# A change to a kernel

A Trainium2 kernel in raw Bass. Each change is traced through the code before it is run; then its result is given, and at the end why.

## The inputs

From the reference program:

~~~python
D_MODEL = 1024
BATCH = 1
SEQ = 1024
DEPTH = 2
CHUNK = 64
N_META = 16
S5_WIDTH = D_MODEL // 2
S5_GROUP = 16
S5_GROUPS = S5_WIDTH // S5_GROUP
S5_STATE = 64
S5_DT_MIN = 1e-3
S5_DT_MAX = 1e-1
DA_HEADS = 4
DA_HEAD_DIM = 64
DA_WIDTH = DA_HEADS * 2 * DA_HEAD_DIM
Q_BLOCK = 128
D_RNN = 1280
LRU_BLOCKS = 10
LRU_BLOCK_W = D_RNN // LRU_BLOCKS
CONV_WIDTH = 4
LRU_C = 8.0
N_GROUPS = 4
EXPERTS_PER_GROUP = 8
N_EXPERTS = N_GROUPS * EXPERTS_PER_GROUP
TOP_K_FINE = 2
D_EXPERT = 512
EXPERT_BLOCK = 128
ALPHA = (2 * DEPTH) ** 0.25
BETA = (8 * DEPTH) ** -0.25
LN_EPS = 1e-5
NEG_INF = -1e30
kernel_name = "hybrid_s5_diffattn_rglru_hmoe_block"
F32 = jnp.float32
~~~

The reference program's inputs, by name, type and shape:

~~~text
x: float32 [1, 1024, 1024]
meta: float32 [16, 1024]
l0_ln1_g: float32 [1024]
l0_ln1_b: float32 [1024]
l0_w_in: float32 [1024, 2048]
l0_s5_lambda_re: float32 [32, 64]
l0_s5_lambda_im: float32 [32, 64]
l0_s5_log_dt: float32 [32]
l0_s5_b_re: float32 [32, 64, 16]
l0_s5_b_im: float32 [32, 64, 16]
l0_s5_c_re: float32 [32, 16, 64]
l0_s5_c_im: float32 [32, 16, 64]
l0_s5_d: float32 [512]
l0_s5_w_glu: float32 [512, 512]
l0_s5_b_glu: float32 [512]
l0_da_lq1: float32 [64]
l0_da_lk1: float32 [64]
l0_da_lq2: float32 [64]
l0_da_lk2: float32 [64]
l0_da_subln_g: float32 [128]
l0_w_out: float32 [1024, 1024]
l0_ln2_g: float32 [1024]
l0_ln2_b: float32 [1024]
l0_moe_w_coarse: float32 [1024, 4]
l0_moe_b_coarse: float32 [4]
l0_moe_w_fine: float32 [4, 1024, 8]
l0_moe_b_fine: float32 [4, 8]
l0_moe_w_gate: float32 [32, 1024, 512]
l0_moe_w_up: float32 [32, 1024, 512]
l0_moe_w_down: float32 [32, 512, 1024]
l1_ln1_g: float32 [1024]
l1_ln1_b: float32 [1024]
l1_w_in: float32 [1024, 2560]
l1_conv_w: float32 [4, 1280]
l1_conv_b: float32 [1280]
l1_lru_w_a: float32 [10, 128, 128]
l1_lru_b_a: float32 [1280]
l1_lru_w_x: float32 [10, 128, 128]
l1_lru_b_x: float32 [1280]
l1_lru_lambda: float32 [1280]
l1_w_out: float32 [1280, 1024]
l1_ln2_g: float32 [1024]
l1_ln2_b: float32 [1024]
l1_moe_w_coarse: float32 [1024, 4]
l1_moe_b_coarse: float32 [4]
l1_moe_w_fine: float32 [4, 1024, 8]
l1_moe_b_fine: float32 [4, 8]
l1_moe_w_gate: float32 [32, 1024, 512]
l1_moe_w_up: float32 [32, 1024, 512]
l1_moe_w_down: float32 [32, 512, 1024]
~~~

## The kernel

This version passes the check below. Parts that the changes do not touch are left out, as marked.

~~~python
from contextlib import ExitStack
import numpy as np
import concourse.bass as bass
from concourse import mybir
P = 128
F32 = mybir.dt.float32
I32 = mybir.dt.int32
U32 = mybir.dt.uint32
ALU = mybir.AluOpType
ACT = mybir.ActivationFunctionType
AX_X = mybir.AxisListType.X
ds = bass.ds
D = 1024
KD = D // P
N_META = 16
SEQ = 1024
T = N_META + SEQ
TILES = [(0, N_META)] + [(N_META + P * i, P) for i in range(SEQ // P)]
NT = len(TILES)
DEPTH = 2
ALPHA = (2 * DEPTH) ** 0.25
LN_EPS = 1e-5
# ... lines 23 to 25 left out
HEADS = 4
HEAD_DIM = 64
LAM_INIT = 0.2
NEG = -1e30
LEAP = 4
STEPS = T // LEAP
# ... lines 32 to 35 left out
NE = GROUPS * PER_GROUP
# ... lines 37 to 43 left out
class Place:
    def __init__(self, nc, start):
        self.nc, self.at = nc, start
    def __call__(self, name, shape, dt=F32):
        self.at = (self.at + 31) // 32 * 32
        t = self.nc.alloc_sbuf_tensor_at(name, [P] + shape, dt, offset=self.at)
        self.at += int(np.prod(shape)) * 4
        assert self.at <= self.nc.sbuf_usable_end, (name, self.at)
        return t
class Order:
    def __init__(self, eng, sem):
        self.eng, self.sem, self.base, self.k = eng, sem, 0, 0
    def __call__(self, ins, wait=True):
# ... lines 57 to 68 left out
def bc(ap, n):
    return ap.unsqueeze(2).to_broadcast([ap.shape[0], ap.shape[1], n])
# ... lines 71 to 74 left out
        def _(pool):
            pool.memset(K.ident[:], 0.0).then_inc(made, 1)
            pool.wait_ge(made, 1)
            pool.affine_select(out=K.ident[:], in_=K.ident[:], compare_op=ALU.not_equal, fill=1.0, base=0,
                               pattern=[[-1, P]], channel_multiplier=1).then_inc(made, 1)
            pool.wait_ge(made, 2)
def s5_and_projections(nc, K, A):
    yT, qT, kT, v_rows = K.yT, K.qT, K.kT, K.v_rows
# ... lines 83 to 93 left out
    at = Place(nc, K.free_loop)
    u = at("s5_u", [S5_PAIRS, STEPS])
    loop_at = at.at
    X = [[at(f"s5_x{b}{c}", [4, 2, WIN + 1]) for c in range(2)] for b in range(2)]
# ... lines 98 to 112 left out
    S = lambda n: small[n][:]
# ... lines 114 to 118 left out
    sem = lambda n: K.sem("s5_" + n)
# ... lines 120 to 125 left out
     h_ready, y_ready, y_copied, glu_ready, sig_done, out_done, tokens_ready, dve_order, pool_order) = map(sem, (
        "a_ready", "a_copied", "w_re_ready", "w_im_ready", "w_turned", "w_copied", "dd_ready", "lag_ready", "lag_copied",
        "bu_ready", "bu_used", "g_ready", "h_ready", "y_ready", "y_copied", "glu_ready", "sig_done", "out_done", "tokens_ready", "dve_order",
        "pool_order"))
# ... lines 130 to 150 left out
    by_token = lambda t: t.rearrange("p (c j) -> p j c", j=LEAP)
    with ExitStack() as ctx:
        psum = lambda n: ctx.enter_context(nc.psum_tensor(n, [P, 512], F32))
        pa, py = [psum(f"s5_pa{i}") for i in range(2)], [psum(f"s5_py{i}") for i in range(2)]
        pb_all = ctx.enter_context(nc.psum_tensor("s5_pb", [P, 4, 512], F32))
        pb = [pb_all[:, i, :] for i in range(4)]
        block = ctx.enter_context(nc.Block())
        @block.sync
        def _(sp):
            for i in range(NT):
                src = meta if i == 0 else x[P * (i - 1):P * i, :]
                sp.dma_start(rows_of(i), src).then_inc(x_loaded[i], 16)
            sp.dma_start(ring[1][:], w_in[:, :, 512:1024]).then_inc(w_loaded[1], 16)
            sp.wait_ge(a_ready, N_U)
            sp.dma_start(ring[0][:], w_in[:, :, 1024:1536]).then_inc(w_loaded[2], 16)
            sp.wait_ge(a_ready, N_U + N_QK // 2)
            sp.dma_start(ring[1][:], w_in[:, :, 1536:2048]).then_inc(w_loaded[3], 16)
            sp.wait_ge(a_ready, N_U + N_QK)
            sp.dma_start(w_glu[:, 0:4, :], A["l0_s5_w_glu"].rearrange("(k p) c -> p k c", p=P)).then_inc(w_loaded[4], 16)
# ... lines 170 to 283 left out
        def _(act):
# ... lines 285 to 297 left out
            def turn(i):
                t0, m = TILES[i]
                act.wait_ge(x_turned, i + 1)
                for h in range(2):
                    act.copy(hT[:, 4 * h:4 * h + 4, :, t0 // LEAP:(t0 + m) // LEAP],
                             pb[2 * (i % 2) + h].rearrange("p (k t) -> p k t", k=4)[:, :, 0:m].rearrange("p k (c j) -> p k j c", j=LEAP)).then_inc(hT_copied, 1)
# ... lines 304 to 318 left out
            for c in range(2):
                for two in range(2):
                    rows = slice(64 * two, 64 * two + 64)
                    src = py[c][rows, :].rearrange("p (s two h) -> p s two h", two=2, h=16)[:, :, two, :]
                    act.mul(CA[rows, :, 0, c, 16 * two:16 * two + 16], src, (1.0, -1.0)[c]).then_inc(c_ready, 1)
            for s in range(S5_PAIRS):
                act.wait_ge(a_ready, s + 1)
                act.copy(u[:, s, :], pa[s % 2][:, 0:STEPS]).then_inc(a_copied, 1)
            for q in range(4):
                for c in range(2):
                    act.wait_ge(w_turned, 2 * q + c + 1)
                    act.copy(w_lhs[:, 4 * q:4 * q + 4, c, :], py[c][:].rearrange("p (s m) -> p s m", s=4)).then_inc(w_copied, 1)
            def bu(st):
                pass
            def lags(_):
                act.wait_ge(m_cleared, 1)
                for q in range(4):
                    act.wait_ge(lag_ready, q + 1)
                    lag = py[q % 2][:].rearrange("p (s d h) -> p s d h", s=4, d=LEAP)
                    for r in range(LEAP):
                        rows = slice(32 * r, 32 * r + 32)
                        act.copy(Mt[rows, 4 * q:4 * q + 4, LEAP - 1 - r:LEAP, :], lag[rows, :, 0:r + 1, :]).then_inc(lag_copied, 1)
            def chunk(n):
                f, j = n // LEAP, n % LEAP
                act.wait_ge(a_ready, N_U + n + 1)
                if f >= HEADS:
# ... lines 345 to 351 stand in the diff
                    act.activation(by_token(yT[:, t, :])[:, jo, :], py[jo % 2][:, 0:STEPS], ACT.Gelu_apprx_tanh).then_inc(y_copied, 1)
            def v(i):
                m = TILES[i][1]
                n = N_U + N_QK + i
                if i == 0:
                    act.wait_ge(h_ready, S5_STEPS)
                act.wait_ge(a_ready, n + 1)
                act.copy(v_rows[0:m, i, :], pa[n % 2][0:m, :]).then_inc(a_copied, 1)
            def glu(j):
# ... lines 361 to 363 left out
                for f in range(4):
                    act.wait_ge(glu_ready, 4 * j + f + 1)
                    act.activation(gate[:, f, o:o + c], pb[f][:, 0:c], ACT.Sigmoid, bias=b_glu[:, f:f + 1]).then_inc(sig_done, 1)
            for name, i in schedule():
                {"bu": bu, "lags": lags, "chunk": chunk, "y": y, "v": v, "glu": glu}[name](i)
            act.wait_ge(a_copied, N_U + N_QK + NT)
        @block.vector
        def _(dve):
            do = Order(dve, dve_order)
# ... lines 373 to 432 left out
            for two in range(2):
                rows = slice(64 * two, 64 * two + 64)
# ... lines 435 to 437 left out
            def square(cur, nxt):
                do(tt(msq[:, 0, :], cur[:, 0, :], cur[:, 0, :], ALU.mult), wait=False)
                do(tt(msq[:, 1, :], cur[:, 1, :], cur[:, 1, :], ALU.mult), wait=False)
                do(tt(msq[:, 2, :], cur[:, 0, :], cur[:, 1, :], ALU.mult))
                do(tt(nxt[:, 0, :], msq[:, 0, :], msq[:, 1, :], ALU.subtract), wait=False)
                do(tt(nxt[:, 1, :], msq[:, 2, :], msq[:, 2, :], ALU.add))
# ... lines 444 to 516 left out
        def _(pool):
# ... lines 518 to 531 left out
            for two in range(2):
                rows = slice(64 * two, 64 * two + 64)
                tt(w_state[rows, 1, :, :, 16 * two:16 * two + 16], by_state(g1)[rows], by_state(g2)[rows], ALU.add).then_inc(w_im_ready, 1)
# ... lines 535 to 537 left out
            for half in range(2):
                k0 = 1 + 2 * half
                power = lambda c: Ap[:, k0:k0 + 2, c, :].rearrange("p k s -> p s k").unsqueeze(3).to_broadcast([P, S5_PAIRS, 2, 32])
                out_of = lambda c: CA[:, :, 0, c, :].unsqueeze(2).to_broadcast([P, S5_PAIRS, 2, 32])
                for c, op in ((0, ALU.add), (1, ALU.subtract)):
                    do(tt(by_power(g1), out_of(c), power(0), ALU.mult), wait=False)
                    do(tt(by_power(g2), out_of(1 - c), power(1), ALU.mult))
                    do(tt(CA[:, :, k0:k0 + 2, c, :], by_power(g1), by_power(g2), op))
            pool.sem_inc(ca_ready, 1)
            for st in range(S5_STEPS):
                b, p0 = (st // 2) % 2, 2 * (st % 2)
                G = [X[b][c][:, p0:p0 + 2, :, 0:WIN] for c in range(2)]
                cj, sj = (t[:, 2 * st:2 * st + 2, 0:WIN].unsqueeze(2).to_broadcast([P, 2, 2, WIN]) for t in (cs, sn))
                pool.wait_ge(g_ready, st + 1)
                do(tt(tg[0][:], G[1], sj, ALU.mult), wait=False)
                do(tt(tg[1][:], G[0], sj, ALU.mult))
                do(tt(G[0], G[0], cj, ALU.mult), wait=False)
                do(tt(G[1], G[1], cj, ALU.mult))
                do(tt(G[0], G[0], tg[0][:], ALU.subtract), wait=False)
# ... lines 557 to 596 stand in the diff
            with nc.allow_non_contiguous_dma(reason="small parameters"):
                for i, n in enumerate(("lq1", "lk1", "lq2", "lk2")):
                    sp.dma_start(lq[i][:], A["l0_da_" + n].rearrange("(a d) -> a d", a=1).to_broadcast([P, HEAD_DIM])).then_inc(loaded, 16)
                sp.dma_start(g[:], A["l0_da_subln_g"].rearrange("(p a) -> p a", a=1)).then_inc(loaded, 16)
            load_w_out(sp, K, 0)
        @block.gpsimd
        def _(pool):
            pool.memset(hide[:], 0.0).then_inc(hide_made, 1)
# ... lines 605 to 823 stand in the diff
class Norm:
    def __init__(self, nc, K, name, at):
        self.K, self.nc = K, nc
        self.st, self.mv, self.ve, self.sd = (at(f"{name}_{n}", [w]) for n, w in (
            ("stats", 12), ("mean_var", 2), ("var_eps", 1), ("dev", 1)))
        self.rs, self.nm = at(name + "_rec_dev", [2]), at(name + "_neg_mean", [2])
        self.gain, self.bias = at(name + "_gain", [D]), at(name + "_bias", [D])
        self.var_ready, self.dev_ready, self.scales_ready, self.xn_ready, self.gained, self.h_ready, self.params = (
            K.sem(f"{name}_{n}") for n in ("var_ready", "dev_ready", "scales_ready", "xn_ready", "gained", "h_ready", "params"))
    def load(self, sp, gain, bias):
        for t, src in ((self.gain, gain), (self.bias, bias)):
            sp.dma_start(t[:], src.rearrange("(a d) -> a d", a=1).to_broadcast([P, D])).then_inc(self.params, 16)
    def statistics(self, dve, do, i):
        m = TILES[i][1]
# ... lines 838 to 841 left out
        dve.tensor_scalar(self.ve[0:m, :], self.mv[0:m, 1:2], LN_EPS, None, ALU.add).then_inc(self.var_ready, 1)
    def scales(self, dve, do, i):
        m, b = TILES[i][1], i % 2
# ... lines 845 to 847 left out
        do(dve.reciprocal(self.rs[0:m, b:b + 1], self.sd[0:m, :]))
        dve.tensor_scalar(self.nm[0:m, b:b + 1], self.mv[0:m, 0:1], self.rs[0:m, b:b + 1], -1.0, ALU.mult, ALU.mult).then_inc(self.scales_ready, 1)
# ... lines 850 to 856 left out
        act.activation(z, z, ACT.Identity, scale=self.rs[0:m, b:b + 1], bias=self.nm[0:m, b:b + 1]).then_inc(self.xn_ready, 1)
# ... lines 858 to 875 left out
def load_w_out(sp, K, layer):
    w, loaded = K.w_out[layer], K.w_out_loaded[layer]
# ... lines 878 to 880 left out
def project_and_norm(nc, K, A, layer, slices, at, residual):
    L = f"l{layer}"
# ... lines 883 to 886 left out
    sem = lambda n: K.sem(f"{L}_out_{n}")
    w_out, w_loaded = K.w_out[layer], K.w_out_loaded[layer]
    r_loaded, res_loaded = sem("r_loaded"), [sem("res_loaded0"), sem("res_loaded1")]
    o_ready, z_done, order, turned, hT_ready, lg_ready, lg_done, stored = map(sem, (
        "o_ready", "z_done", "order", "turned", "hT_ready", "lg_ready", "lg_done", "stored"))
    with ExitStack() as ctx:
        po = [[ctx.enter_context(nc.psum_tensor(f"{L}_po{b}{h}", [P, 512], F32)) for h in range(2)] for b in range(2)]
        pt = [ctx.enter_context(nc.psum_tensor(f"{L}_pt{h}", [P, 4, P], F32)) for h in range(2)]
        pl = ctx.enter_context(nc.psum_tensor(f"{L}_pl", [P, 36], F32))
        block = ctx.enter_context(nc.Block())
# ... lines 897 to 916 left out
        def _(pe):
# ... lines 918 to 923 left out
            def turn(i):
                m = TILES[i][1]
                pe.wait_ge(norm.h_ready, i + 1)
                for k in range(KD):
                    last = pe.transpose(pt[k // 4][:, k % 4, 0:m], K.H[0:m, i, P * k:P * k + P], K.ident[0:m, 0:m])
                last.then_inc(turned, 1)
# ... lines 930 to 951 left out
        def _(act):
            for i in range(NT + 1):
                if i >= 1:
                    m = TILES[i - 1][1]
                    act.wait_ge(turned, i)
                    for h in range(2):
                        act.copy(hT[:, 4 * h:4 * h + 4, 0:m], pt[h][:, :, 0:m]).then_inc(hT_ready, 1)
                if i < NT:
                    norm.act(act, i)
# ... lines 961 to 985 left out
        def _(pool):
            for i in range(NT - 1):
                norm.add_bias(pool, i)
HALF = 64
# ... lines 990 to 993 left out
NOVER = 30
NCOL = MAIN + NOVER
MAX_HALVES = T // HALF
NO_ROW = 1.0e6
UNITS, EARLY_UNITS = 8, 6
# ... lines 999 to 1007 left out
        self.big, self.rank, self.column, self.x, self.at = big, rank, column, x, at
# ... lines 1009 to 1018 left out
    seen, last = [], {}
# ... lines 1020 to 1025 left out
        last[it.e] = n
    return items, seen, last
def expert_buffers(nc, K, layer):
    L = f"l{layer}"
    at = Place(nc, K.base)
    E = K.E = Kept(nc)
# ... lines 1032 to 1035 left out
    E.loaded = [nc.alloc_semaphore(f"{L}_unit_loaded{i}") for i in range(UNITS)]
# ... lines 1037 to 1049 left out
def route(nc, K, layer):
    L = f"l{layer}"
    expert_buffers(nc, K, layer)
    at = Place(nc, K.E.free - (UNITS - EARLY_UNITS) * KD * F * 4)
    n = lambda name, shape, dt=F32: at(f"{L}_rt_{name}", shape, dt)
    iota, slots, rev, thr, tok = n("iota", [P]), n("slots", [P]), n("rev", [8]), n("thr", [MAX_HALVES]), n("tok", [NT])
    tri, ones, valid, lower = n("tri", [P]), n("ones", [P]), n("valid", [NT]), n("lower", [1])
    cm, vm, dif, G, v4 = n("cm", [NT]), n("vm", [NT]), n("dif", [NT, 4]), n("G", [NT, 4]), n("v4", [NT, 4])
    pg, f48, sel, v8 = n("pg", [NT]), n("f48", [NT, 4, 8]), n("sel", [NT, 8]), n("v8", [NT, 8])
    top = [n("top1", [NT]), n("top2", [NT])]
# ... lines 1060 to 1066 left out
    sq = n("sq", [NE, NE])
    places = n("places", [2, NT, NE])
    qf, add = n("qf", [NT, NE]), n("add", [NT, NE])
# ... lines 1070 to 1073 left out
    ov = n("ov", [NOVER])
    ind, ind2 = (t[:].rearrange("p i j -> p (i j)")[:, 0:NOVER * NE].rearrange("p (i j) -> p i j", j=NE) for t in (Pm, sq))
    sem = lambda x: K.sem(f"{L}_rt_{x}")
    made, order, exp_in, exp_done, m_ready, cum_ready, r_ready, r_used, tab_ready, ranked = map(sem, (
# ... lines 1078 to 1080 left out
    with nc.psum_tensor(L + "_p_cum", [P, 2, 512], F32) as pc, nc.psum_tensor(L + "_p_tab", [P, 3, NCOL], F32) as ptab, nc.Block() as block:
        @block.sync
        def _(sp):
            sp.wait_ge(ranked, 1)
            for u in range(EARLY_UNITS):
                if u % 3 == 0:
                    e = rank_register(sp, K, u // 3)
                load_unit(sp, K.E, u, e, K.E.loaded[u])
        @block.gpsimd
        def _(pool):
            kw = dict(allow_small_or_imprecise_dtypes=True)
# ... lines 1092 to 1105 left out
        def _(act):
            act.wait_ge(exp_in, 1)
            act.activation(dif[:], dif[:], ACT.Exp).then_inc(exp_done, 1)
            act.wait_ge(exp_in, 2)
            act.activation(e2[:], e2[:], ACT.Exp).then_inc(exp_done, 1)
# ... lines 1111 to 1123 left out
        def _(dve):
# ... lines 1125 to 1197 left out
            by_token = lambda v: v[:].unsqueeze(1).to_broadcast([P, NT, NE])
# ... lines 1199 to 1225 left out
            for h in range(2):
                rows = slice(HALF * h, HALF * h + HALF)
# ... lines 1228 to 1244 left out
def main_experts(nc, K, layer):
    L = f"l{layer}"
    E = K.E
    at = Place(nc, E.free)
    n = lambda name, shape, dt=F32: at(f"{L}_ex_{name}", shape, dt)
    K.ex = ex = {}
# ... lines 1251 to 1263 left out
    sem = lambda x: K.sem(f"{L}_main_{x}")
    pair = lambda x: [sem(x + "0"), sem(x + "1")]
    gathered, scattered = map(pair, ("gathered", "scattered"))
    x_turned, xT_a, xT_v, g_ready, u_ready, silu_done, hid_done, h_turned, hT_ready, ya_ready, yv_ready, y_a, y_v, paced = map(sem, (
        "x_turned", "xT_a", "xT_v", "g_ready", "u_ready", "silu_done", "hid_done", "h_turned", "hT_ready", "ya_ready", "yv_ready",
        "y_a", "y_v", "paced"))
    with ExitStack() as ctx:
        psum = lambda x, s: ctx.enter_context(nc.psum_tensor(f"{L}_main_{x}", s, F32))
        pg, pu, ph = psum("pg", [P, 512]), psum("pu", [P, 512]), psum("ph", [P, 4, P])
        px, py = [psum(f"px{i}", [P, 4, P]) for i in range(2)], [psum(f"py{i}", [P, 512]) for i in range(2)]
        block = ctx.enter_context(nc.Block())
# ... lines 1275 to 1442 left out
def over_experts(nc, K, layer):
    L = f"l{layer}"
# ... lines 1445 to 1448 left out
    sem = lambda x: K.sem(f"{L}_over_{x}")
    pair = lambda x: [sem(x + "0"), sem(x + "1")]
    loaded = [pair(x) for x in ("g_loaded", "u_loaded", "d_loaded")]
    gathered, scattered = map(pair, ("gathered", "scattered"))
    x_turned, xT_a, xT_v, g_ready, u_ready, silu_done, hid_done, h_turned, hT_ready, y_ready, y_a, idx_done, paced, over_done = map(sem, (
        "x_turned", "xT_a", "xT_v", "g_ready", "u_ready", "silu_done", "hid_done", "h_turned", "hT_ready", "y_ready",
        "y_a", "idx_done", "paced", "over_done"))
    with ExitStack() as ctx:
        psum = lambda x, s: ctx.enter_context(nc.psum_tensor(f"{L}_over_{x}", s, F32))
        pg, pu, ph, py = psum("pg", [P, 256]), psum("pu", [P, 256]), psum("ph", [P, 2, P]), psum("py", [P, 512])
        px = [psum(f"px{i}", [P, 4, P]) for i in range(2)]
        block = ctx.enter_context(nc.Block())
# ... lines 1461 to 1477 left out
        def _(sp):
            def step(i, j, par):
                e = sp.value_load(K.over[0:1, ds(j, 1)], min_val=0, max_val=NE - 1)
                if not (isinstance(j, int) and j < 2):
                    sp.wait_ge(y_ready, j - 1)
                for kind in range(3):
                    load_unit(sp, E, 3 * par + kind, e, loaded[kind][par])
            each(sp, step)
# ... lines 1486 to 1534 left out
        def _(act):
            def step(i, j, par):
                act.wait_ge(x_turned, j + 1)
                act.copy(xT[par][:, 0:4, 0:HALF], px[0][:, :, 0:HALF]).then_inc(xT_a, 1)
                act.wait_ge(g_ready, j + 1)
                act.activation(sil[:, 0:256], pg[:], ACT.Silu).then_inc(silu_done, 1)
                act.wait_ge(y_ready, j + 1)
                act.wait_ge(idx_done, 3 * j + 3)
                act.mul(yb[par][:, 0:512], py[:], gc[par][:, 0:1]).then_inc(y_a, 1)
            each(act, step)
        @block.vector
        def _(dve):
            def step(i, j, par):
                dve.wait_ge(x_turned, j + 1)
                dve.tensor_copy(xT[par][:, 4:8, 0:HALF], px[1][:, :, 0:HALF]).then_inc(xT_v, 1)
                dve.wait_ge(u_ready, j + 1)
                dve.wait_ge(silu_done, j + 1)
                dve.tensor_tensor(hid[par][:, 0:256], sil[:, 0:256], pu[:], ALU.mult).then_inc(hid_done, 1)
                dve.wait_ge(h_turned, j + 1)
                dve.tensor_copy(hT[:, 0:2, :], ph[:]).then_inc(hT_ready, 1)
            each(dve, step)
def combine_and_norm(nc, K, A, layer):
    L, lastl = f"l{layer}", layer == DEPTH - 1
    at = Place(nc, K.base)
    K.hT = None if lastl else at("h2T", [KD, T])
# ... lines 1560 to 1562 left out
    sem = lambda n: K.sem(f"{L}_cb_{n}")
    y_loaded = [sem(f"y_loaded{i}") for i in range(YB)]
    y_summed, z_done, order, turned, hT_ready, stored = map(sem, ("y_summed", "z_done", "order", "turned", "hT_ready", "stored"))
    with ExitStack() as ctx:
        pt = [[ctx.enter_context(nc.psum_tensor(f"{L}_cpt{b}{h}", [P, 4, P], F32)) for h in range(2)] for b in range(2)]
        block = ctx.enter_context(nc.Block())
        @block.sync
        def _(sp):
            norm.load(sp, A[L + "_ln2_g"], A[L + "_ln2_b"])
            for i in range(1 if lastl else 0, NT):
                t0, m = TILES[i]
                sp.wait_ge(norm.h_ready, i + 1)
                out = K.out[t0 - N_META:t0 - N_META + m, :] if lastl else K.h2_dram[t0:t0 + m, :]
                sp.dma_start(out, K.H[0:m, i, :]).then_inc(stored, 16)
            sp.wait_ge(stored, 16 * (NT - 1 if lastl else NT))
# ... lines 1578 to 1606 left out
        def _(pe):
            if not lastl:
                for i in range(NT):
                    m = TILES[i][1]
                    pe.wait_ge(norm.h_ready, i + 1)
                    if i >= 2:
                        pe.wait_ge(hT_ready, 2 * (i - 1))
                    for k in range(KD):
                        last = pe.transpose(pt[i % 2][k // 4][:, k % 4, 0:m], K.H[0:m, i, P * k:P * k + P], K.ident[0:m, 0:m])
                    last.then_inc(turned, 1)
# ... lines 1617 to 1637 left out
    at = Place(nc, K.free_hT)
    K.y1T = at("y1T", [NB, T])
    K.free_y1T = at.at
# ... lines 1641 to 1650 left out
    sem = lambda n: K.sem("lru_" + n)
    loaded, w_loaded = sem("loaded"), [sem("w_loaded0"), sem("w_loaded1")]
# ... lines 1653 to 1661 left out
        pa = [ctx.enter_context(nc.psum_tensor(f"lru_pa{i}", [P, 512], F32)) for i in range(2)]
        block = ctx.enter_context(nc.Block())
# ... lines 1664 to 1704 left out
        def _(pe):
            with pe.Fori(0, NB // 2) as i:
                for par in range(2):
                    products(pe, i, 2 * i + par, par)
# ... lines 1709 to 1727 left out
        def _(act):
            for counted in (rec_copied, gelu_done, sig_done):
                act.sem_inc(counted, 1)
            act.wait_ge(z_in, 1)
            act.activation(m1[:], m1[:], ACT.Exp, scale=-1.0).then_inc(z_exp, 1)
            with act.Fori(0, NB // 2) as i:
                for par in range(2):
                    acts(act, 2 * i + par, par)
# ... lines 1736 to 1800 left out
    def sem(self, name):
        self.sems.append(self.nc.alloc_semaphore(name))
        return self.sems[-1]
# ... lines 1804 to 1807 left out
def hybrid_block_kernel(nc, A, out):
    K = Kept(nc)
    K.A = A
    K.out = out.rearrange("a b d -> (a b) d")
    scratch = lambda n, rows: nc.dram_tensor(n, [rows, D], F32, kind="Internal").ap()
    K.h1_dram, K.h2_dram, K.y_dram = scratch("h1_rows", T), scratch("h2_rows", T), scratch("expert_rows", 2 * T)
    at = Place(nc, nc.sbuf_base)
    K.ident, K.logits = at("ident", [P]), at("logits", [NT, 36])
    K.tok_idx, K.half_row, K.gates = at("tok_idx", [NCOL], U32), at("half_row", [NCOL], U32), at("gates", [NCOL])
    K.x_idx, K.big_row, K.big_gate = at("x_idx", [N_X], U32), at("big_row", [N_BIG], U32), at("big_gate", [N_BIG])
    K.rank_expert, K.over = at("rank_expert", [NE], I32), at("over", [NOVER + 1], I32)
    K.base = at.at
    H_BYTES = NT * D * 4
    K.h_at = (nc.sbuf_usable_end - H_BYTES) // 32 * 32
    K.H = nc.alloc_sbuf_tensor_at("H", [P, NT, D], F32, offset=K.h_at)
    W_BYTES = [KD * D * 4, NB * D * 4]
    K.w_out0_at, K.w_out1_at = ((K.h_at - w) // 32 * 32 for w in W_BYTES)
    K.w_out = [Place(nc, K.w_out0_at)("w_out0", [KD, D]), Place(nc, K.w_out1_at)("w_out1", [NB, D])]
    K.w_out_loaded = [nc.alloc_semaphore(f"w_out{i}_loaded") for i in range(2)]
    at = Place(nc, K.base)
    K.yT = at("yT", [4, T])
    K.free_yT = at.at
    K.qT, K.kT, K.v_rows = at("qT", [HEADS, T]), at("kT", [HEADS, T]), at("v_rows", [NT, 512])
    K.free_loop = at.at
# ... lines 1832 to 1848 left out
    K.free_hT = K.base + KD * T * 4
# ... lines 1850 to 1872 left out
~~~

## The check

Each version is built for the chip and then run in the instruction-level simulator with its race detector on. The run must end, and the outputs must be finite and agree with the reference within bounds. A version can fail by a data race, a semaphore race, a deadlock, NaN or inf, wrong values, a read of memory that it has not written, or a refusal by the build. The simulator fills memory that was never written with NaN and refuses most reads of bytes that still belong to an earlier tile.

## Change 1, to the kernel above

~~~diff
--- before.py
+++ after.py
@@ -345,7 +345,7 @@
                     act.wait_ge(bu_ready, K_NEEDS[f - HEADS])
                 if n == 0:
                     act.wait_ge(lag_ready, 4)
-                act.copy(by_token((qT if f < HEADS else kT)[:, f % HEADS, :])[:, j, :], pa[n % 2][:, 0:STEPS]).then_inc(a_copied, 1)
+                act.mul(by_token((qT if f < HEADS else kT)[:, f % HEADS, :])[:, j, :], pa[n % 2][:, 0:STEPS], -HEAD_DIM ** -0.5 if f < HEADS else 1.0).then_inc(a_copied, 1)
             def y(t):
                 for jo in range(LEAP):
                     act.wait_ge(y_ready, LEAP * t + jo + 1)
@@ -557,40 +557,39 @@
                 do(tt(G[1], G[1], tg[1][:], ALU.add))
                 pool.sem_inc(h_ready, 1)
 def attention(nc, K, A):
-    at = Place(nc, K.free_loop)
+    at, top = Place(nc, K.free_loop), Place(nc, K.h_at)
     K.daT = at("daT", [HEADS, T])
     K.free_da = at.at
-    top = Place(nc, K.h_at)
-    v_rows = K.v_rows
-    probs = [[top(f"prob{b}{c}", [T]) for c in range(2)] for b in range(2)]
-    w = at("w_rows", [T])
-    tail_sb = at("scores_tail_sb", [2, N_META])
-    mx2, l2 = at("row_max2", [2]), at("row_sum2", [2, 2])
-    wT = at("w_cols", [NT, P])
+    PROBS, LAG = 3, 2
+    probs = [[at(f"prob{b}{c}", [T]) for c in range(2)] for b in range(PROBS)]
+    w = [top(f"w_rows{i}", [T]) for i in range(2)]
+    wT = [at(f"w_cols{i}", [NT, P]) for i in range(2)]
+    tail_sb, mx2 = at("scores_tail_sb", [2, N_META]), at("row_min2", [2])
+    l2 = at("row_sum2", [2, 2])
+    mn, l, r, nl = at("row_min", [4]), at("row_sum", [PROBS, 2]), at("row_rec", [4, 2]), at("row_nl", [2])
     hide, ones = at("hide", [P]), at("ones64", [64])
     lq = [at(f"lq{i}", [HEAD_DIM]) for i in range(4)]
-    ldot, lexp, nlam = at("ldot", [2]), at("lexp", [2]), at("nlam", [1])
-    prod = at("lprod", [HEAD_DIM])
-    mx, nb, r, nl = at("row_max", [2]), at("row_bias", [2]), at("row_rec", [2]), at("row_nl", [1])
-    sums = [at(f"row_sum{b}", [2]) for b in range(2)]
+    ldot, lexp, nlam, prod = at("ldot", [2]), at("lexp", [2]), at("nlam", [1]), at("lprod", [HEAD_DIM])
+    sq, ss, rs, g = at("o_sq", [2, P]), at("o_ss", [NT, HEADS]), at("o_rs", [NT, HEADS]), at("subln", [1])
     assert at.at <= K.w_out0_at
-    o_sb, sq = top("o_rows", [NT, 512]), top("o_sq", [2 * P])
-    ss, rs, g = top("o_ss", [NT * HEADS]), top("o_rs", [NT * HEADS]), top("subln", [1])
-    scale = HEAD_DIM ** -0.5
+    o_sb = top("o_rows", [NT, 512])
     sem = lambda n: K.sem("da_" + n)
-    (loaded, hide_made, lam_ready, s_ready, nb_ready, exp_done, w_ready, tp_ready, tp_copied, o_ready, o_copied,
-     dve_order, lexp_done, tp_clear, met, tail_done) = map(sem, (
-        "loaded", "hide_made", "lam_ready", "s_ready", "nb_ready", "exp_done", "w_ready", "tp_ready",
-        "tp_copied", "o_ready", "o_copied", "dve_order", "lexp_done", "tp_clear", "met", "tail_done"))
-    GRP = [i // 4 + 1 for i in range(NT)]
-    TPH = sum(GRP)
-    WIDE = 1024
-    tp_at = lambda qi: sum(GRP[:qi])
+    (loaded, hide_made, lam_ready, lexp_done, s_ready, mn_ready, exp_done, w_ready, turned, turned_a, turned_v, o_ready, o_copied,
+     squared, dve_order, tail_done, tail_made) = map(sem, (
+        "loaded", "hide_made", "lam_ready", "lexp_done", "s_ready", "mn_ready", "exp_done", "w_ready", "turned", "turned_a",
+        "turned_v", "o_ready", "o_copied", "squared", "dve_order", "tail_done", "tail_made"))
+    ms_ready, sd_ready, on_ready, oT_ready, oT_copied, g_ready = map(sem, ("ms_ready", "sd_ready", "on_ready", "oT_ready", "oT_copied", "g_ready"))
+    WIDE, PER = 1024, 4
+    units = [(hd, qi) for hd in range(HEADS - 1) for qi in range(NT)] + [(HEADS - 1, qi) for qi in reversed(range(NT))]
+    U = len(units)
+    groups = [-(-(qi + 1) // PER) for _, qi in units]
+    first_group = [sum(groups[:u]) for u in range(U + 1)]
+    tails = [sum(qi == NT - 1 for _, qi in units[:u]) for u in range(U + 1)]
     with ExitStack() as ctx:
-        S = [ctx.enter_context(nc.psum_tensor(f"scores{c}", [P, WIDE], F32)) for c in range(2)]
-        tail = ctx.enter_context(nc.psum_tensor("scores_tail", [P, 2, N_META], F32))
-        tps = [ctx.enter_context(nc.psum_tensor(f"tp{i}", [P, 4, P], F32)) for i in range(2)]
-        po = ctx.enter_context(nc.psum_tensor("po", [P, 512], F32))
+        S = [ctx.enter_context(nc.psum_tensor(f"scores{i}", [P, WIDE], F32)) for i in range(3)]
+        tp = ctx.enter_context(nc.psum_tensor("turned_w", [P, PER, P], F32))
+        out_bank = ctx.enter_context(nc.psum_tensor("weighed", [P, 512], F32))
+        po, tail = out_bank[:, 0:P], out_bank[:, P:P + 2 * N_META].rearrange("p (c n) -> p c n", c=2)
         block = ctx.enter_context(nc.Block())
         @block.sync
         def _(sp):
@@ -605,219 +604,212 @@
             pool.memset(ones[:], 1.0).then_inc(hide_made, 1)
             pool.wait_ge(hide_made, 2)
             for c in range(2):
-                pool.memset(hide[64 * c:64 * c + 1, 0:64], NEG).then_inc(hide_made, 1)
+                pool.memset(hide[64 * c:64 * c + 1, 0:64], -NEG).then_inc(hide_made, 1)
             pool.wait_ge(hide_made, 4)
-        def scores(pe, hd, par, qi):
-            q0, m = TILES[qi]
+        def cuts(u):
+            q0, m = TILES[units[u][1]]
             n = q0 + m
-            cuts = list(range(0, n, 512)) + [n]
-            def columns(c, a, b):
-                r = slice(64 * c, 64 * c + 64)
-                place = lambda a, b: S[c][0:m, a:b] if a < WIDE else tail[0:m, c, a - WIDE:b - WIDE]
-                lo = max(a, n - 64) if qi else b
-                if lo > a:
-                    last = pe.matmul(place(a, min(lo, b)), K.qT[r, hd, q0:q0 + m], K.kT[r, hd, a:min(lo, b)], start=True, stop=True)
-                if lo < b:
-                    pe.matmul(place(lo, b), K.qT[r, hd, q0:q0 + m], K.kT[r, hd, lo:b], start=True, stop=False)
-                    last = pe.matmul(place(lo, b), hide[r, 0:m], ones[r, 0:b - lo], start=False, stop=True)
-                return last
-            if n > WIDE:
-                for c in range(2):
-                    columns(c, WIDE, n).then_inc(tail_done, 1)
-                    if c == 0:
-                        pe.wait_ge(tail_done, 2 * hd + 1)
-            for c in range(2):
-                if qi == 0:
-                    pe.wait_ge(exp_done, 1 + hd * NT * 2)
-                    pe.sem_inc(met, 1)
-                else:
-                    pe.wait_ge(exp_done, 1 + (hd * NT + qi) * 2 + c - 1)
-                for a, b in zip(cuts, cuts[1:]):
-                    if a < WIDE:
-                        last = columns(c, a, b)
-                last.then_inc(s_ready, 1)
-        def turn_w(pe, hd, par, qi):
-            q0, m = TILES[qi]
-            pe.wait_ge(w_ready, 1 + hd * NT + qi + 1)
-            for gq in range(GRP[qi]):
-                pe.wait_ge(tp_copied, 1 + hd * TPH + tp_at(qi) + gq - 1)
-                tp = tps[(par * TPH + tp_at(qi) + gq) % 2]
-                if qi == 0:
-                    pe.sem_inc(met, 1)
-                for kt in range(4 * gq, min(4 * gq + 4, qi + 1)):
-                    k0, kk = TILES[kt]
-                    last = pe.transpose(tp[0:kk, kt % 4, 0:m], w[0:m, k0:k0 + kk], K.ident[0:m, 0:m])
-                last.then_inc(tp_ready, 1)
-        def weigh(pe, hd, par, qi):
-            q0, m = TILES[qi]
-            pe.wait_ge(tp_copied, 1 + hd * TPH + tp_at(qi) + GRP[qi])
-            pe.wait_ge(o_copied, 1 + hd * NT + qi)
-            if qi == 0:
-                pe.sem_inc(met, 1)
-            for kt in range(qi + 1):
-                kk = TILES[kt][1]
-                last = pe.matmul(po[0:m, 0:P], wT[0:kk, kt, 0:m], v_rows[0:kk, kt, P * hd:P * hd + P], start=kt == 0, stop=kt == qi)
-            last.then_inc(o_ready, 1)
+            ends = list(range(0, n, 512)) + [n]
+            return q0, m, n, list(zip(ends, ends[1:]))
         @block.tensor
         def _(pe):
-            pe.sem_inc(tp_ready, 1)
             pe.wait_ge(hide_made, 4)
-            pe.wait_ge(tp_clear, 2)
-            def head(hd, par):
-                for qi in range(NT):
-                    if qi == 0:
-                        scores(pe, hd, par, 0)
-                    if qi + 1 < NT:
-                        scores(pe, hd, par, qi + 1)
-                    if qi:
-                        weigh(pe, hd, par, qi - 1)
-                    turn_w(pe, hd, par, qi)
-                weigh(pe, hd, par, NT - 1)
-            for hd in range(HEADS):
-                head(hd, hd % 2)
-        def exps(act, hd, qi, c):
-            q0, m = TILES[qi]
-            n = q0 + m
-            if c == 0:
-                act.wait_ge(w_ready, 1 + hd * NT + qi - 1)
-            act.wait_ge(nb_ready, (hd * NT + qi) * 2 + c + 1)
-            prob, kw = probs[qi % 2][c], dict(bias=nb[0:m, c:c + 1], scale=scale)
-            if n <= WIDE:
-                act.activation(prob[0:m, 0:n], S[c][0:m, 0:n], ACT.Exp, accum_out=sums[qi % 2][0:m, c:c + 1], **kw).then_inc(exp_done, 1)
-            else:
-                act.activation(prob[0:m, 0:WIDE], S[c][0:m, :], ACT.Exp, accum_out=l2[0:m, c, 0:1], **kw)
-                act.activation(prob[0:m, WIDE:n], tail_sb[0:m, c, :], ACT.Exp, accum_out=l2[0:m, c, 1:2], **kw).then_inc(exp_done, 1)
-        def copies(act, hd, par, qi):
-            m = TILES[qi][1]
-            for gq in range(GRP[qi]):
-                act.wait_ge(tp_ready, 1 + hd * TPH + tp_at(qi) + gq + 1)
-                tp = tps[(par * TPH + tp_at(qi) + gq) % 2]
-                n = min(4, qi + 1 - 4 * gq)
-                act.copy(wT[:, 4 * gq:4 * gq + n, 0:m], tp[:, 0:n, 0:m]).then_inc(tp_copied, 1)
-        @block.scalar
-        def _(act):
-            act.sem_inc(tp_copied, 1)
-            act.sem_inc(exp_done, 1)
-            act.wait_ge(lam_ready, 2)
-            act.activation(lexp[:], ldot[:], ACT.Exp).then_inc(lexp_done, 1)
-            def head(hd, par):
-                for qi in range(NT):
-                    if qi == 0:
-                        exps(act, hd, 0, 0)
-                        exps(act, hd, 0, 1)
-                    if qi + 1 < NT:
-                        exps(act, hd, qi + 1, 0)
-                    copies(act, hd, par, qi)
-                    if qi + 1 < NT:
-                        exps(act, hd, qi + 1, 1)
-            for hd in range(HEADS):
-                head(hd, hd % 2)
-        def maxima(dve, do, hd, qi):
-            q0, m = TILES[qi]
-            n = q0 + m
-            for c in range(2):
-                dve.wait_ge(s_ready, (hd * NT + qi) * 2 + c + 1)
-                if n <= WIDE:
-                    do(dve.tensor_reduce(mx[0:m, c:c + 1], S[c][0:m, 0:n], AX_X, ALU.max))
-                else:
-                    if c == 0:
-                        do(dve.tensor_copy(tail_sb[0:m, :, :], tail[0:m, :, :]))
-                    do(dve.tensor_reduce(mx2[0:m, 0:1], S[c][0:m, :], AX_X, ALU.max), wait=False)
-                    do(dve.tensor_reduce(mx2[0:m, 1:2], tail_sb[0:m, c, :], AX_X, ALU.max))
-                    do(dve.tensor_reduce(mx[0:m, c:c + 1], mx2[0:m, :], AX_X, ALU.max))
-                dve.tensor_scalar(nb[0:m, c:c + 1], mx[0:m, c:c + 1], -scale, None, ALU.mult).then_inc(nb_ready, 1)
-        def combine(dve, do, hd, qi):
-            q0, m = TILES[qi]
-            n = q0 + m
-            dve.wait_ge(exp_done, 1 + (hd * NT + qi) * 2 + 2)
-            prob, l = probs[qi % 2], sums[qi % 2]
-            if n > WIDE:
-                do(dve.tensor_reduce(l[0:m, :], l2[0:m, :, :], AX_X, ALU.add))
-            do(dve.reciprocal(r[0:m, :], l[0:m, :]))
-            do(dve.tensor_tensor(nl[0:m, :], r[0:m, 1:2], nlam[0:m, :], ALU.mult))
-            do(dve.tensor_scalar(prob[1][0:m, 0:n], prob[1][0:m, 0:n], nl[0:m, 0:1], None, ALU.mult))
-            dve.wait_ge(tp_ready, 1 + hd * TPH + tp_at(qi))
-            dve.scalar_tensor_tensor(out=w[0:m, 0:n], in0=prob[0][0:m, 0:n], scalar=r[0:m, 0:1], in1=prob[1][0:m, 0:n],
-                                     op0=ALU.mult, op1=ALU.add).then_inc(w_ready, 1)
-        def out_copy(dve, hd, qi):
-            m = TILES[qi][1]
-            dve.wait_ge(o_ready, hd * NT + qi + 1)
-            dve.tensor_copy(o_sb[0:m, qi, P * hd:P * hd + P], po[0:m, 0:P]).then_inc(o_copied, 1)
-        @block.vector
-        def _(dve):
-            do = Order(dve, dve_order)
-            dve.sem_inc(w_ready, 1)
-            dve.sem_inc(o_copied, 1)
-            for tp in tps:
-                dve.memset(tp[:], 0.0).then_inc(tp_clear, 1)
-            do(dve.memset(o_sb[:, 0, :], 0.0))
-            dve.wait_ge(loaded, 80)
-            dve.tensor_tensor_reduce(prod[:], lq[0][:], lq[1][:], 1.0, 0.0, ALU.mult, ALU.add, ldot[:, 0:1]).then_inc(lam_ready, 1)
-            dve.wait_ge(lam_ready, 1)
-            dve.tensor_tensor_reduce(prod[:], lq[2][:], lq[3][:], 1.0, 0.0, ALU.mult, ALU.add, ldot[:, 1:2]).then_inc(lam_ready, 1)
-            dve.wait_ge(lexp_done, 1)
-            do(dve.tensor_tensor(nlam[:], lexp[:, 1:2], lexp[:, 0:1], ALU.subtract))
-            do(dve.tensor_scalar(nlam[:], nlam[:], -LAM_INIT, None, ALU.add))
-            def head(hd):
-                for qi in range(NT):
-                    if qi == 0:
-                        maxima(dve, do, hd, 0)
-                    combine(dve, do, hd, qi)
-                    if qi + 1 < NT:
-                        maxima(dve, do, hd, qi + 1)
-                    if qi:
-                        out_copy(dve, hd, qi - 1)
-                out_copy(dve, hd, NT - 1)
-            for hd in range(HEADS):
-                head(hd)
-            dve.wait_ge(o_copied, 1 + HEADS * NT)
-    with nc.psum_tensor("p_oT", [P, 2, 4, P], F32) as ps, nc.Block() as block:
-        ms_ready, sd_ready, on_ready, oT_ready, oT_copied, g_ready = map(sem, ("ms_ready", "sd_ready", "on_ready", "oT_ready", "oT_copied", "g_ready"))
-        order2, squared = sem("dve_order2"), sem("squared")
-        sq_a = probs[0][0]
-        BY_ACT = NT // 2
-        @block.vector
-        def _(dve):
-            do = Order(dve, order2)
-            do(dve.tensor_scalar(g[:], g[:], 1.0 - LAM_INIT, None, ALU.mult), wait=False)
-            for i in range(BY_ACT, NT):
-                for h in range(HEADS):
-                    o = o_sb[:, i, P * h:P * h + P]
-                    do(dve.tensor_tensor_reduce(sq[:, P * ((HEADS * i + h) % 2):P * ((HEADS * i + h) % 2) + P], o, o, 1.0, 0.0, ALU.mult, ALU.add, ss[:, HEADS * i + h:HEADS * i + h + 1]), wait=h == HEADS - 1 or h == 1)
-            dve.wait_ge(squared, HEADS * BY_ACT)
-            dve.tensor_scalar(ss[:], ss[:], 1.0 / P, LN_EPS, ALU.mult, ALU.add).then_inc(ms_ready, 1)
-            dve.wait_ge(sd_ready, 1)
-            do(dve.reciprocal(rs[:], rs[:]))
-            ov = o_sb[:].rearrange("p i (h e) -> p (i h) e", h=HEADS)
-            for i in range(NT):
-                v = ov[:, HEADS * i:HEADS * i + HEADS, :]
-                dve.tensor_tensor(v, v, bc(rs[:, HEADS * i:HEADS * i + HEADS], P), ALU.mult).then_inc(on_ready, 1)
-            dve.wait_ge(on_ready, NT)
-        @block.scalar
-        def _(act):
-            for n in range(HEADS * BY_ACT):
-                i, h = n // HEADS, n % HEADS
-                if n >= 2:
-                    act.wait_ge(squared, n - 1)
-                act.activation(sq_a[:, P * (n % 2):P * (n % 2) + P], o_sb[:, i, P * h:P * h + P], ACT.Square,
-                               accum_out=ss[:, n:n + 1]).then_inc(squared, 1)
-            act.wait_ge(ms_ready, 1)
-            act.activation(rs[:], ss[:], ACT.Sqrt).then_inc(sd_ready, 1)
-            act.wait_ge(order2, 1)
-            for i in range(NT):
-                q0, m = TILES[i]
-                act.wait_ge(oT_ready, i + 1)
-                act.mul(K.daT[:, :, q0:q0 + m], ps[:, i % 2, :, 0:m], g[:, 0:1]).then_inc(oT_copied, 1)
-        @block.tensor
-        def _(pe):
+            def scores(u):
+                hd, qi = units[u]
+                q0, m, n, parts = cuts(u)
+                if u:
+                    pe.wait_ge(exp_done, 2 * u - 1)
+                if n > WIDE and u > LAG + 1:
+                    pe.wait_ge(o_copied, u - LAG - 1)
+                rows = [slice(64 * c, 64 * c + 64) for c in range(2)]
+                if n > WIDE:
+                    for c in range(2):
+                        pe.matmul(tail[0:m, c, :], K.qT[rows[c], hd, q0:q0 + m], K.kT[rows[c], hd, WIDE:n], start=True, stop=False)
+                        pe.matmul(tail[0:m, c, :], hide[rows[c], 0:m], ones[rows[c], 0:n - WIDE], start=False, stop=True).then_inc(tail_made, 1)
+                        pe.wait_ge(tail_made, 2 * tails[u] + c + 1)
+                for a, b in reversed(parts):
+                    if a >= WIDE:
+                        continue
+                    place = lambda c, a, b: S[(2 * u + c) % 3][0:m, a:b]
+                    lo = max(a, n - 64) if qi else b
+                    for c in range(2):
+                        last = pe.matmul(place(c, a, b), K.qT[rows[c], hd, q0:q0 + m], K.kT[rows[c], hd, a:b], start=True, stop=lo >= b)
+                        if lo >= b and a == 0:
+                            last.then_inc(s_ready, 1)
+                    if lo < b:
+                        for c in range(2):
+                            last = pe.matmul(place(c, lo, b), hide[rows[c], 0:m], ones[rows[c], 0:b - lo], start=False, stop=True)
+                            if a == 0:
+                                last.then_inc(s_ready, 1)
+            def turn(u, j):
+                hd, qi = units[u]
+                q0, m = TILES[qi]
+                n = first_group[u] + j
+                if j == 0:
+                    pe.wait_ge(w_ready, u + 1)
+                if n:
+                    pe.wait_ge((turned_a, turned_v)[(n - 1) % 2], (n - 1) // 2 + 1)
+                for kt in range(PER * j, min(PER * j + PER, qi + 1)):
+                    k0, kk = TILES[kt]
+                    last = pe.transpose(tp[0:kk, kt % PER, 0:m], w[u % 2][0:m, k0:k0 + kk], K.ident[0:m, 0:m])
+                last.then_inc(turned, 1)
+            def weigh(u, j):
+                hd, qi = units[u]
+                m = TILES[qi][1]
+                n = first_group[u] + j
+                pe.wait_ge((turned_a, turned_v)[n % 2], n // 2 + 1)
+                if j == 0 and u:
+                    pe.wait_ge(o_copied, u)
+                if j == 0 and tails[min(u + LAG + 2, U)]:
+                    pe.wait_ge(tail_done, tails[min(u + LAG + 2, U)])
+                for kt in range(PER * j, min(PER * j + PER, qi + 1)):
+                    kk = TILES[kt][1]
+                    last = pe.matmul(po[0:m, :], wT[u % 2][0:kk, kt, 0:m], K.v_rows[0:kk, kt, P * hd:P * hd + P], start=kt == 0, stop=kt == qi)
+                if j == groups[u] - 1:
+                    last.then_inc(o_ready, 1)
+            for u in range(-1, U + LAG):
+                if u + 1 < U:
+                    scores(u + 1)
+                for j in range(max(groups)):
+                    if 0 <= u - LAG + 1 < U and j < groups[u - LAG + 1]:
+                        turn(u - LAG + 1, j)
+                    if 0 <= u - LAG < U and j < groups[u - LAG]:
+                        weigh(u - LAG, j)
             for i in range(NT):
                 q0, m = TILES[i]
                 pe.wait_ge(on_ready, i + 1)
                 if i >= 2:
                     pe.wait_ge(oT_copied, i - 1)
                 for h in range(HEADS):
-                    last = pe.transpose(ps[:, i % 2, h, 0:m], o_sb[0:m, i, P * h:P * h + P], K.ident[0:m, 0:m])
+                    last = pe.transpose(S[i % 2][:, P * h:P * h + m], o_sb[0:m, i, P * h:P * h + P], K.ident[0:m, 0:m])
                 last.then_inc(oT_ready, 1)
+        def copies(eng, op, u, parity, done):
+            qi = units[u][1]
+            m = TILES[qi][1]
+            for j in range(groups[u]):
+                n = first_group[u] + j
+                if n % 2 != parity:
+                    continue
+                eng.wait_ge(turned, n + 1)
+                if u >= 2:
+                    eng.wait_ge(o_ready, u - 1)
+                k0, k1 = PER * j, min(PER * j + PER, qi + 1)
+                whole = [k for k in range(k0, k1) if TILES[k][1] == P]
+                if k0 == 0:
+                    ins = op(wT[u % 2][0:N_META, 0, 0:m], tp[0:N_META, 0, 0:m])
+                    if not whole:
+                        ins.then_inc(done, 1)
+                if whole:
+                    op(wT[u % 2][:, whole[0]:k1, 0:m], tp[:, whole[0] - k0:k1 - k0, 0:m]).then_inc(done, 1)
+        @block.scalar
+        def _(act):
+            act.wait_ge(lam_ready, 2)
+            act.activation(lexp[:], ldot[:], ACT.Exp).then_inc(lexp_done, 1)
+            def exps(u, c):
+                q0, m, n, _ = cuts(u)
+                x = 2 * u + c
+                if u >= PROBS and c == 0:
+                    act.wait_ge(w_ready, u - PROBS + 1)
+                act.wait_ge(mn_ready, x + 1)
+                s, prob, kw = S[x % 3], probs[u % PROBS][c], dict(bias=mn[0:m, x % 4:x % 4 + 1], scale=-1.0)
+                if n <= WIDE:
+                    act.activation(prob[0:m, 0:n], s[0:m, 0:n], ACT.Exp, accum_out=l[0:m, u % PROBS, c:c + 1], **kw).then_inc(exp_done, 1)
+                else:
+                    act.activation(prob[0:m, 0:WIDE], s[0:m, :], ACT.Exp, accum_out=l2[0:m, c, 0:1], **kw)
+                    act.activation(prob[0:m, WIDE:n], tail_sb[0:m, c, :], ACT.Exp, accum_out=l2[0:m, c, 1:2], **kw).then_inc(exp_done, 1)
+            def out(u):
+                hd, qi = units[u]
+                m = TILES[qi][1]
+                act.wait_ge(o_ready, u + 1)
+                act.mul(o_sb[0:m, qi, P * hd:P * hd + P], po[0:m, :], r[0:m, u % 4, 0:1]).then_inc(o_copied, 1)
+            for u in range(-1, U + LAG):
+                if u + 1 < U:
+                    exps(u + 1, 0)
+                if 0 <= u - LAG + 1 < U:
+                    copies(act, act.copy, u - LAG + 1, 0, turned_a)
+                if u + 1 < U:
+                    exps(u + 1, 1)
+                if 0 <= u - LAG < U:
+                    out(u - LAG)
+            act.wait_ge(ms_ready, 1)
+            act.activation(rs[:], ss[:], ACT.Sqrt).then_inc(sd_ready, 1)
+            act.wait_ge(g_ready, 1)
+            for i in range(NT):
+                q0, m = TILES[i]
+                act.wait_ge(oT_ready, i + 1)
+                act.mul(K.daT[:, :, q0:q0 + m], S[i % 2][:, 0:512].rearrange("p (h q) -> p h q", h=HEADS)[:, :, 0:m], g[:, 0:1]).then_inc(oT_copied, 1)
+        @block.vector
+        def _(dve):
+            do = Order(dve, dve_order)
+            do(dve.memset(ss[:], 0.0), wait=False)
+            do(dve.memset(o_sb[:, 0, :], 0.0))
+            dve.wait_ge(loaded, 80)
+            dve.tensor_tensor_reduce(prod[:], lq[0][:], lq[1][:], 1.0, 0.0, ALU.mult, ALU.add, ldot[:, 0:1]).then_inc(lam_ready, 1)
+            dve.wait_ge(lam_ready, 1)
+            dve.tensor_tensor_reduce(prod[:], lq[2][:], lq[3][:], 1.0, 0.0, ALU.mult, ALU.add, ldot[:, 1:2]).then_inc(lam_ready, 1)
+            dve.tensor_scalar(g[:], g[:], 1.0 - LAM_INIT, None, ALU.mult).then_inc(g_ready, 1)
+            dve.wait_ge(lexp_done, 1)
+            do(dve.tensor_tensor(nlam[:], lexp[:, 1:2], lexp[:, 0:1], ALU.subtract))
+            do(dve.tensor_scalar(nlam[:], nlam[:], -LAM_INIT, None, ALU.add))
+            def minimum(u, c):
+                q0, m, n, _ = cuts(u)
+                x = 2 * u + c
+                s = S[x % 3]
+                dve.wait_ge(s_ready, x + 1)
+                if x >= 4:
+                    dve.wait_ge(exp_done, x - 3)
+                if n <= WIDE:
+                    dve.tensor_reduce(mn[0:m, x % 4:x % 4 + 1], s[0:m, 0:n], AX_X, ALU.min).then_inc(mn_ready, 1)
+                else:
+                    if c == 0:
+                        dve.wait_ge(w_ready, max(u - 1, 0))
+                        dve.tensor_copy(tail_sb[0:m, :, :], tail[0:m, :, :]).then_inc(tail_done, 1)
+                        dve.wait_ge(tail_done, tails[u] + 1)
+                    do(dve.tensor_reduce(mx2[0:m, 0:1], s[0:m, :], AX_X, ALU.min), wait=False)
+                    do(dve.tensor_reduce(mx2[0:m, 1:2], tail_sb[0:m, c, :], AX_X, ALU.min))
+                    dve.tensor_reduce(mn[0:m, x % 4:x % 4 + 1], mx2[0:m, :], AX_X, ALU.min).then_inc(mn_ready, 1)
+                    dve.wait_ge(mn_ready, x + 1)
+            def combine(u):
+                q0, m, n, _ = cuts(u)
+                dve.wait_ge(exp_done, 2 * u + 2)
+                prob, lu, ru = probs[u % PROBS], l[0:m, u % PROBS, :], r[0:m, u % 4, :]
+                if n > WIDE:
+                    do(dve.tensor_reduce(lu, l2[0:m, :, :], AX_X, ALU.add))
+                if u >= 4:
+                    dve.wait_ge(o_copied, u - 3)
+                do(dve.reciprocal(ru, lu))
+                do(dve.scalar_tensor_tensor(out=nl[0:m, u % 2:u % 2 + 1], in0=lu[:, 0:1], scalar=nlam[0:m, :], in1=ru[:, 1:2], op0=ALU.mult, op1=ALU.mult))
+                if u >= 2:
+                    dve.wait_ge(turned, first_group[u - 1])
+                dve.scalar_tensor_tensor(out=w[u % 2][0:m, 0:n], in0=prob[1][0:m, 0:n], scalar=nl[0:m, u % 2:u % 2 + 1], in1=prob[0][0:m, 0:n],
+                                         op0=ALU.mult, op1=ALU.add).then_inc(w_ready, 1)
+            def square(u):
+                hd, qi = units[u]
+                m = TILES[qi][1]
+                dve.wait_ge(o_copied, u + 1)
+                if u >= 2:
+                    dve.wait_ge(squared, u - 1)
+                o = o_sb[0:m, qi, P * hd:P * hd + P]
+                dve.tensor_tensor_reduce(sq[0:m, u % 2, :], o, o, 1.0, 0.0, ALU.mult, ALU.add, ss[0:m, qi, hd:hd + 1]).then_inc(squared, 1)
+            for u in range(-1, U + LAG + 1):
+                if u + 1 < U:
+                    minimum(u + 1, 0)
+                if 0 <= u < U:
+                    combine(u)
+                if u + 1 < U:
+                    minimum(u + 1, 1)
+                if 0 <= u - LAG + 1 < U:
+                    copies(dve, dve.tensor_copy, u - LAG + 1, 1, turned_v)
+                if 0 <= u - LAG - 1 < U:
+                    square(u - LAG - 1)
+            dve.wait_ge(squared, U)
+            dve.tensor_scalar(ss[:], ss[:], 1.0 / P, LN_EPS, ALU.mult, ALU.add).then_inc(ms_ready, 1)
+            dve.wait_ge(sd_ready, 1)
+            do(dve.reciprocal(rs[:], rs[:]))
+            for i in range(NT):
+                v = o_sb[:, i, :].rearrange("p (h e) -> p h e", h=HEADS)
+                dve.tensor_tensor(v, v, bc(rs[:, i, :], P), ALU.mult).then_inc(on_ready, 1)
+            dve.wait_ge(on_ready, NT)
 def load_rows(eng, buf, source, i, sem):
     m = TILES[i][1]
     eng.dma_start(buf[0:m, :], source(i)).then_inc(sem, 16)
~~~

### Trace

1. Diff in order.
   - `chunk`: the copy into `qT`/`kT` becomes `act.mul`, factor `-HEAD_DIM ** -0.5` for q and 1.0 for k.
   - Buffers: three `probs` pairs, two `w`, two `wT`, `mn` of 4, `l` of 3, `r` of 4, `nl` of 2. `tail_sb`, `l2` and `mx2` stay single.
   - PSUM: `S` is three 4 KiB tensors, `tp` one bank, and `out_bank` holds both `po` and `tail`.
   - Units: heads 0 to 2 ascending, head 3 by `reversed(range(NT))`.
   - Mask: `-NEG`, with minimum in place of maximum.
   - PE, ACT and DVE get a pipeline over `u` with lag 2; the tail phase of RMS scaling and transposes moves into the same block.

2. Arithmetic. `-HEAD_DIM ** -0.5` is -(64^-0.5) = -0.125, so S holds the negated scaled scores. The mask adds +1e30, `minimum` finds mn, and `scale=-1.0, bias=mn` gives exp(mn - S), which is 0 where masked. `w` = prob1·(l0·nlam·r1) + prob0, and `out` multiplies by r0. This equals the former combination.

3. Space. PSUM: 3·2 + 1 + 1 = 8 banks, exactly full. SBUF `top`: 2·4160 + 18432 = 26752 bytes, below the 36864 of H. `at` grows mainly by the probs (24960) and the second wT (4608). From base it reaches about 122 KB, under `w_out0_at` for a usable end near 208 KiB. The printed assert checks it.

4. Does `scores(u)` overwrite live S? It writes x = 2u and 2u+1 into slots last held by x = 2u-3 and 2u-2. `pe.wait_ge(exp_done, 2 * u - 1)` means x up to 2u-2 are finished. For u=1 the slots are 2 and 0, and exp 0 is done. Each exp waits for `mn_ready`, so the DVE reads are over too. The two row halves go to different tensors, hence different banks.

5. `s_ready`: `reversed(parts)` leaves a=0 last. At n=528 the first part is (512,528), then (0,512) with lo=464, and the increment sits on its mask matmul. At n=1040, lo=976 and a=0 has lo>=b, so the plain matmul increments. Each c increments once, in order.

6. `tp`: group n waits for copy n-1 on `turned_a` or `turned_v`, at (n-1)//2+1. Even groups belong to ACT and odd to DVE, so the counts match. Tile 0 is copied on 16 partitions only, the rest on all 128, so nothing unwritten is read. `wT[u%2]` reuse is held by `o_ready, u - 1`, and `w[u%2]` by `turned, first_group[u - 1]`.

7. Can `tail` and `po` collide in their bank? Before `scores(v)` the latest weigh is v-4, and `o_copied, u - LAG - 1` = v-3 covers it. `weigh(u,0)` waits for `tails[u+4]`, which counts units through u+3, the last scored. The c=0 and c=1 tails, on different row tiles, are separated by `tail_made`. No weigh group is open during scores, so clearing the written-bits costs nothing.

8. Tail units: qi=8 has n = 912+128 = 1040 > 1024. They are u = 8, 17, 26, and, because head 3 runs backwards, u = 27. So 26 and 27 are adjacent, and each single buffer needs a check there.

9. `tail_sb`: may `minimum(27,0)` overwrite it while `exps(26,1)` reads? The DVE waits are s_ready 55, exp_done 51 and w_ready 26, none naming exp 53. But `scores(27)` waits for o_copied 24, which is `out(23)`. ACT issues that in iteration 25 after `exps(26,1)`. The Trainium skill states the ScalarE queue as strict FIFO, and `out(23)` completing behind the exp makes this ordered, if completion follows that FIFO. This one is taken as closed.

10. `mx2` is followed by `dve.wait_ge(mn_ready, x + 1)`. `mn[x%4]` waits for exp x-4.

11. `l2`: who reads it for unit 26? `combine(26)`, by `do(dve.tensor_reduce(lu, l2[0:m, :, :], AX_X, ALU.add))`, after exp_done 54. Who writes it next? `exps(27, 0)`, with `accum_out=l2[0:m, c, 0:1]` and `l2[0:m, c, 1:2]` at c=0. Its waits are:
    - `w_ready, u - PROBS + 1` = 25, met by combines 0 to 24.
    - `mn_ready, x + 1` = 55, met by `minimum(27,0)`.

12. Does mn_ready 55 imply the reduction? DVE iteration 26 runs `minimum(27, 0)`, then `combine(26)`, then `minimum(27, 1)`. The 55th increment comes before the l2 read. The wait inside `minimum(27,0)` is `w_ready, max(u - 1, 0)` = 26, covering only combine(25). The PE route gives no help: scores(27) needs exp_done 53 and o_copied 24, both independent of combine(26).

13. Does any ACT wait between `exps(26,1)` and `exps(27,0)` help? Only `out(23)` stands there, waiting for o_ready 24. `copies(25)`, whose `turned` chain needs w_ready 26, comes after `exps(27,0)`, and would still cover only combine(25). Hence ACT may write l2[:,0,:] while or before DVE reads it. Three prob slots do not cover the single l2. If ACT wins, unit 26's first row sum takes unit 27's numbers; if DVE wins, the values are right, but the pair stays unordered.

14. Earlier tail units: at u=8 and 17 the next l2 writer is nine units later, and its w_ready wait (15 for u=17) covers combine(8). So the fault occurs only at 26/27.

15. Deadlock around it: scores(27) needs out(23), which needs weigh(23), which needs tail_done 3 from `minimum(26,0)`. That needs w_ready 25 and scores(26), both earlier. `combine(26)` needs turns through unit 24, issued in PE iteration 25 before scores(27). ACT's `copies(24)` needs DVE's odd-group copies of unit 23, which follow `minimum(25,1)`; that needs only scores and exp_done 48. No cycle appears.

16. Rest: `r[u%4]` is guarded by o_copied u-3, and `l[u%3]` by w_ready. `sq` is guarded by `squared, u - 1`. `ss` is memset and `o_sb[:, 0, :]` cleared, so the full-partition scaling reads written bytes. Final transposes into S[i%2] follow on_ready, long after all exps, and reuse waits for oT_copied i-1.

17. Weighing: arithmetic, banks, space and progress hold on the printed lines. The one unclosed pair is DVE's read of `l2` for unit 26 against ACT's write for unit 27, created by the reversed last head. It exists on every schedule as an unordered pair, whatever values result. A data race report is forecast, ahead of any wrong value.

Verdict before the run: it fails with a data race (chance of passing: 10 in 100).

### Result

The version failed with a data race.

~~~text
RaceCondition: Single-core race (core 0)
READ(row_sum2_2667) without proper synchronization with prior op WRITE(row_sum2_2667) which is Activation instruction #266, but this READ is only synchronized with Activation instructions through #265.
Prior Instruction I-3851 : ACT Activation wait:S[da_mn_ready]>=55 out=[dt.float32@prob00_2655_set:[[1040, 128], [1, 1024]], dt.float32@row_sum2_2667_set:[[4, 128], [1, 1]]] in=[dt.float32@scores0_set:[[1024, 128], [1, 1024]], dt.float32@row_min_2668_set+2:[[4, 128], [1, 1]], -1, 0] func=ActivationFunctionType.Exp 
Current Instruction I-4538 : DVE TensorReduce wait:S[da_exp_done]>=54 out=[dt.float32@row_sum_2669_set+4:[[6, 128], [1, 2]]] in=[dt.float32@row_sum2_2667_set:[[4, 128], [2, 2], [1, 2]]] op=AluOpType.add axis=AxisListType.X  update:S[da_dve_order]++1
~~~

## Trying a fix

Steps 11 to 14 found it. `da_mn_ready` 55 marks `exps(27, 0)`, which writes `row_sum2_2667`; `da_exp_done` 54 marks `combine(26)`, whose output offset 4 is `l` slot 26 % 3. Adjacent tail units need separate `l2` slots, which keeps the pipeline and adds no wait.

~~~diff
--- before.py
+++ after.py
@@ -566,5 +566,5 @@
     wT = [at(f"w_cols{i}", [NT, P]) for i in range(2)]
     tail_sb, mx2 = at("scores_tail_sb", [2, N_META]), at("row_min2", [2])
-    l2 = at("row_sum2", [2, 2])
+    l2 = at("row_sum2", [2, 2, 2])
     mn, l, r, nl = at("row_min", [4]), at("row_sum", [PROBS, 2]), at("row_rec", [4, 2]), at("row_nl", [2])
     hide, ones = at("hide", [P]), at("ones64", [64])
@@ -716,6 +716,6 @@
                     act.activation(prob[0:m, 0:n], s[0:m, 0:n], ACT.Exp, accum_out=l[0:m, u % PROBS, c:c + 1], **kw).then_inc(exp_done, 1)
                 else:
-                    act.activation(prob[0:m, 0:WIDE], s[0:m, :], ACT.Exp, accum_out=l2[0:m, c, 0:1], **kw)
-                    act.activation(prob[0:m, WIDE:n], tail_sb[0:m, c, :], ACT.Exp, accum_out=l2[0:m, c, 1:2], **kw).then_inc(exp_done, 1)
+                    act.activation(prob[0:m, 0:WIDE], s[0:m, :], ACT.Exp, accum_out=l2[0:m, u % 2, c, 0:1], **kw)
+                    act.activation(prob[0:m, WIDE:n], tail_sb[0:m, c, :], ACT.Exp, accum_out=l2[0:m, u % 2, c, 1:2], **kw).then_inc(exp_done, 1)
             def out(u):
                 hd, qi = units[u]
@@ -775,5 +775,5 @@
                 prob, lu, ru = probs[u % PROBS], l[0:m, u % PROBS, :], r[0:m, u % 4, :]
                 if n > WIDE:
-                    do(dve.tensor_reduce(lu, l2[0:m, :, :], AX_X, ALU.add))
+                    do(dve.tensor_reduce(lu, l2[0:m, u % 2, :, :], AX_X, ALU.add))
                 if u >= 4:
                     dve.wait_ge(o_copied, u - 3)
~~~

Units 8 and 26 use slot 0, units 17 and 27 slot 1. `exps(27, 0)` waits for `w_ready` 25, which covers `combine(17)`, so each reuse is ordered. The buffer grows from 16 to 32 bytes, still one 32-byte step of `Place`, and no semaphore count moves. The remaining risk is a fault hidden behind the stop in unit 26, in the descending head or the closing phase; the recount of their waits finds none. Chance of passing: 90 in 100.

The patched version passed the check.

The pass confirms that the reported pair was the fault and that the runs show nothing behind it; the patched version was not run on a chip. The patch cures it: the two units use different storage, at the price of 16 bytes, and no engine gets a new wait. The try says adjacent tail units "need separate `l2` slots". They do not have to: a wait in `exps(27, 0)` for `w_ready` 27 would also order them. No other printed place needs the mend.

## Why change 1 failed

The deciding rule is in the Trainium skill, "Trainium Architecture — The Big Picture": engines run in parallel and are ordered only by semaphores. In the earlier kernel every head ran upward, so tail units lay nine apart, and the `w_ready` wait of `exps` covered the old read. A chip could give unit 26 a wrong row sum; nothing in the code fixes either order there (not run).

The trace in hindsight. The forecast was right, and steps 11 to 13 decided it. The counts recompute, `w_ready` 26 for `minimum(27,0)` and `o_copied` 24 for `scores(27)` among them. The patched version keeps `tail_sb`, the shared `tail`/`po` bank and the eight PSUM banks unchanged, so the check raises nothing against steps 3, 7, 9 and 15. Step 9 rested on ACT completing in queue order, and that pass settles it for the simulator only. The slot `u % 2` suits tail units that are adjacent or nine apart; two units two apart would share a slot, and the `w_ready` wait of `exps` covers only the combine three units back. The body of `Order` is left out, so steps using `do` take its wait on trust. The message does not show which order a chip would take.

To carry over. When a pipeline is deepened or the unit order is changed, list every buffer left single, find the two closest units that use it, and check that the later writer waits, directly or through other engines, for an increment that comes only after the earlier read is done. The reader's own increment or one on a later compute instruction of its engine serves; one made before the read does not.
